# A change to a kernel

A Trainium2 kernel in raw Bass. Each change is traced through the code before it is run; then its result is given, and at the end why.

## The inputs

From the reference program:

~~~python
D_MODEL = 1024
BATCH = 1
SEQ = 2048
DEPTH = 1
DEC_BATCH = 8
DEC_SEQ = 8
PAST_LEN = 2048
PAGE_SIZE = 128
CONV_DIM = 1024
CONV_WIDTH = 3
N_HEADS = 8
N_KV_HEADS = 2
HEAD_DIM = 128
ATT_DIM = N_HEADS * HEAD_DIM
N_IDX_HEADS = 8
IDX_DIM = 64
TOPK_MAX = 256
Q_BLOCK = 128
EPS = 1e-6
NEG_INF = -1e30
kernel_name = "gated_conv_dsa_parallel_hybrid_step"
_drawn_inputs = setup_inputs
def setup_inputs(seed: int = 0) -> dict:
    key = jax.random.key(seed)
    ks = jax.random.split(key, 24)
    f32 = jnp.float32
    n_pages = PAST_LEN // PAGE_SIZE
    n_used = DEC_BATCH * n_pages
    n_phys = n_used + max(1, n_used // 4)
    p_cols = int(sum(_proj_sizes()))
    page_table = jax.random.permutation(ks[0], n_phys)[:n_used].reshape(DEC_BATCH, n_pages).astype(jnp.int32)
    nrm = lambda k, shape, s: jax.random.normal(k, shape, f32) * s
    return {
        "x_prompt": nrm(ks[1], (BATCH, SEQ, D_MODEL), 1.0),
        "x_sample": nrm(ks[2], (DEC_BATCH, DEC_SEQ, D_MODEL), 1.0),
        "c_prompt": nrm(ks[3], (BATCH, D_MODEL), 1.0),
        "c_sample": nrm(ks[4], (DEC_BATCH, D_MODEL), 1.0),
        "cache_k": nrm(ks[5], (DEPTH, n_phys, PAGE_SIZE, N_KV_HEADS, HEAD_DIM), 1.0),
        "cache_v": nrm(ks[6], (DEPTH, n_phys, PAGE_SIZE, N_KV_HEADS, HEAD_DIM), 1.0),
        "cache_kidx": nrm(ks[7], (DEPTH, n_phys, PAGE_SIZE, IDX_DIM), 1.0),
        "state_conv": nrm(ks[8], (DEPTH, DEC_BATCH, CONV_WIDTH - 1, CONV_DIM), 1.0),
        "page_table": page_table,
        "norm_g": 1.0 + nrm(ks[9], (DEPTH, D_MODEL), 0.05),
        "w_mod": nrm(ks[10], (DEPTH, D_MODEL, 3 * D_MODEL), 0.5 * D_MODEL ** -0.5),
        "b_mod": nrm(ks[11], (DEPTH, 3 * D_MODEL), 0.02),
        "w_in": nrm(ks[12], (DEPTH, D_MODEL, p_cols), D_MODEL ** -0.5),
        "conv_w": nrm(ks[13], (DEPTH, CONV_WIDTH, CONV_DIM), CONV_WIDTH ** -0.5),
        "q_norm": 1.0 + nrm(ks[14], (DEPTH, HEAD_DIM), 0.05),
        "k_norm": 1.0 + nrm(ks[15], (DEPTH, HEAD_DIM), 0.05),
        "w_proj_a": nrm(ks[16], (DEPTH, CONV_DIM, D_MODEL), CONV_DIM ** -0.5),
        "w_proj_b": nrm(ks[17], (DEPTH, ATT_DIM, D_MODEL), ATT_DIM ** -0.5),
        "w_out": nrm(ks[18], (DEPTH, D_MODEL, D_MODEL), D_MODEL ** -0.5),
    }
def setup_inputs(seed=0):
    import zlib
    import numpy as np
    out = dict(_drawn_inputs(seed))
    spreads = {}
    factors = {'cache_k': 6.474, 'cache_v': 5.188, 'cache_kidx': 5.534, 'q_norm': 8.0}
    for name, (base, spread) in spreads.items():
        noise = np.random.default_rng([zlib.crc32(name.encode()), seed]).standard_normal(out[name].shape)
        drawn = base * np.exp(spread * noise) if base else spread * noise
        out[name] = __import__('jax').numpy.asarray(drawn.astype(out[name].dtype))
    for name, factor in factors.items():
        out[name] = (out[name] * factor).astype(out[name].dtype)
    return out
~~~

## The kernel

This version passes the check below. Parts that the changes do not touch are left out, as marked.

~~~python
from contextlib import ExitStack
import numpy as np
import concourse.bass as bass
from concourse import mybir
F32, F32R = mybir.dt.float32, mybir.dt.float32r
BF16, F16 = mybir.dt.bfloat16, mybir.dt.float16
U32, I32 = mybir.dt.uint32, mybir.dt.int32
ALU = mybir.AluOpType
ACT = mybir.ActivationFunctionType
AX_X = mybir.AxisListType.X
P = 128
D = 1024
SEQ = 2048
NSEQ, NNEW = 8, 8
PAGE = 128
NPAGES = 16
PAST = NPAGES * PAGE
RUN = PAST // P
PER_PAGE = PAGE // RUN
HEADS, KV, HD = 8, 2, 128
IH, ID = 8, 64
# ... lines 22 to 24 left out
TILE = 512
TILES = SEQ // TILE
BLOCKS = TILE // P
# ... lines 28 to 35 stand in the diff
_at = 0
for _name, _size in SIZES:
    OFFSET[_name] = _at
    _at += _size
PROJ_A = [("ki", 0)] + [("qi", i) for i in range(IH // 2)] + [("q", h) for h in range(HEADS)] \
    + [("k", h) for h in range(KV)] + [("v", h) for h in range(KV)]
PROJ_B = [(n, f) for f in range(KC) for n in ("uh", "uc", "ub", "za")] \
# ... lines 43 to 46 left out
GEMMS = [(t, n, f) for t in range(TILES) for n, f in PROJ_A + PROJ_B + OUT_B + OUT_Y]
WEIGHTS = len(GEMMS) // TILES
# ... lines 49 to 55 left out
    def mark(self, *event):
        self.n += self.by
        self.values[event] = self.n
        return self.sem, self.by
    def at(self, *event):
        return self.sem, self.values[event] if self.known else 1
    def end(self):
        return self.sem, max(self.values.values(), default=1)
def program(nc, ins, outs, plan):
    known = bool(plan)
    ctx = ExitStack()
    def signal(name, by=1):
        return Signal(ctx.enter_context(nc.semaphore(name)), plan.setdefault(name, {}), known, by)
    banks = plan.setdefault("banks", {})
    def bank(*key):
        return banks[key] if known else 4
    base = (nc.sbuf_base + 63) // 64 * 64
    cursor = [base]
    def region(size):
        at = cursor[0]
        cursor[0] += (size + 63) // 64 * 64
        assert cursor[0] <= nc.sbuf_usable_end, (cursor[0], nc.sbuf_usable_end)
        return at
    def at(name, shape, dt, offset):
        return nc.alloc_sbuf_tensor_at(name, shape, dt, offset=offset)
    def own(name, shape, dt=F32):
        size = int(np.prod(shape[1:])) * (2 if dt in (BF16, F16) else 4)
        return at(name, shape, dt, region(size))
    rKT, rV, rKH, rKL = region(16384), region(16384), region(8192), region(8192)
    rH, rW, rB, rM, rS = region(32768), region(24576), region(32768), region(16384), region(32768)
    KT = at("KT", [P, KV, SEQ], F32, rKT)
    V = at("V", [P, SEQ // P, KV * HD], F32, rV)
# ... lines 88 to 107 left out
    SZB = at("SZB", [P, KC, TILE], F32, rB)
    GB = at("GB", [P, KC, TILE], F32, rB + 16384)
# ... lines 110 to 118 left out
    MW = [at(f"MW{i}", [P, KC, TILE], F32, a) for i, a in enumerate((rS, rS + 16384, rB + 16384, rKT))]
# ... lines 120 to 126 stand in the diff
    QLOW = [at(f"QLOW{i}", [P, 2, P], F32R, rT + 3 * 2048 + 2048 * i) for i in range(2)]
    QHIGH = [at(f"QHIGH{i}", [P, 2, P], F32R, rT + 3 * 2048 + 1024 + 2048 * i) for i in range(2)]
    rJ = region(4224)
# ... lines 130 to 135 left out
    ident = own("ident", [P, P])
    ones = own("ones", [P, P])
    COL = own("COL", [P, 58])
    MOD = own("MOD", [P, 24, 9])
    AM = own("AM", [P, KC, 9])
# ... lines 141 to 147 stand in the diff
    h_in = lambda t, k: HIN[t][k % len(HIN[t])]
# ... lines 149 to 156 left out
    RIN = small(84, 4).rearrange("p (u h) -> p u h", u=2)
# ... lines 158 to 211 left out
    sKPT = [at(f"sKPT{i}", [P, TILE], F32, a) for i, a in enumerate(
        [rW + 16384 + 2048 * i for i in range(4)] + [rB + 16384 + a for a in (2048, 4096, 10240, 12288)])]
# ... lines 214 to 219 stand in the diff
    C9 = at("C9", [9, D], F32, rM + 4096)
# ... lines 221 to 223 left out
    PIECE = own("PIECE", [P, 1], I32)
    TABLEF = own("TABLEF", [P, NSEQ])
    PIECEF = own("PIECEF", [P, 1])
    ROW = own("ROW", [P, NSEQ], U32)
    QROW = own("QROW", [P, 4, NSEQ], U32)
    QROWF = at("QROWF", [P, 4, NSEQ], F32, rGT)
    PS = ctx.enter_context(nc.psum_tensor("ps", [P, 8, TILE], F32))
    ps = [PS[:, i, :] for i in range(8)]
# ... lines 232 to 240 left out
    biased, conv_t, conv_store, constants_v, xs_mod = (
        signal(n) for n in ("biased", "conv_t", "conv_store", "constants_v", "xs_mod"))
# ... lines 243 to 255 left out
    PAGE_SLOT, PAGE_AHEAD, PAGE_STEP = [0, 1, 2, 3, 16, 17, 18], [None] * 7, [None] * 7
# ... lines 257 to 274 left out
    AFTER_PAGES = range(len(PROJ_A) + len(PROJ_B), len(PROJ_A) + len(PROJ_B) + 3)
    w_in_ = [signal(f"w_in{i}", 16) for i in range(3)]
    w_out = [signal(f"w_out{i}", 16) for i in range(3)]
# ... lines 278 to 286 stand in the diff
    k_out, ki_out, v_out, s_out = (signal(n, 16) for n in ("k_out", "ki_out", "v_out", "s_out"))
    constants = signal("constants")
# ... lines 289 to 297 left out
    product, evac = signal("product"), signal("evac")
    aux_done, root, kt_ready, w8_ready, a_done = (
        signal(n) for n in ("aux_done", "root", "kt_ready", "w8_ready", "a_done"))
    quad_root, quad_turned, quad_done = signal("quad_root"), signal("quad_turned"), signal("quad_done")
    idx_done, relu, scored, causal, mask = (signal(n) for n in ("idx_done", "relu", "scored", "causal", "mask"))
    kx_t, kx_high, kx_split, s_idx, s_sum, s_score_t = (
# ... lines 304 to 314 stand in the diff
    gated, y_t, y_sum = signal("gated"), signal("y_t"), signal("y_sum")
    s_bx_copy, s_kt, s_kt_act, s_kt_dve, s_qk, s_row_max, s_exp, s_pt, s_pt_copy, s_scaled, s_pv, s_turned, s_attn, s_logits = (
        signal(n) for n in ("s_bx_copy", "s_kt", "s_kt_act", "s_kt_dve", "s_qk", "s_row_max", "s_exp", "s_pt",
                            "s_pt_copy", "s_scaled", "s_pv", "s_turned", "s_attn", "s_logits"))
    s_kt_copy = lambda u, c, g: (s_kt_act if g % 2 == 0 else s_kt_dve).at(u, c, g)
# ... lines 320 to 325 stand in the diff
    def pieces(w):
# ... lines 327 to 335 left out
    UNITS = [(b, pr) for b in range(BLOCKS) for pr in range(HEADS // 2)]
    PT_USES = [(t, u, c) for t in range(TILES) for u, (b, pr) in enumerate(UNITS) for c in range((BLOCKS * t + b + 2) // 2)]
# ... lines 338 to 348 stand in the diff
            engine.wait_ge(*pv.at(*PT_USES[before]))
    scores = lambda t: SC0 if t == 0 else SC
    late_blocks = lambda t: (2, 3) if t == TILES - 1 else ()
    late_runs = lambda t, u: [(b, r) for b in late_blocks(t) for r in range(4) if u == 4 * (b - 2) + r]
# ... lines 353 to 368 left out
    def _(sp):
        def load_w(j):
            if j >= len(GEMMS):
                return
            if j >= 3:
                sp.wait_ge(*product.at(j - 3, last_part(GEMMS[j - 3][0])))
                if j - 3 < WEIGHTS:
                    sp.wait_ge(*w_out[j % 3].at(j - 3))
            if j < WEIGHTS:
                sp.dma_start(WR[j % 3][:, :, :], weights(*GEMMS[j])).then_inc(*w_in_[j % 3].mark(j))
            else:
                i = j % WEIGHTS
                if j < 2 * WEIGHTS:
                    sp.wait_ge(*w_out[i % 3].at(i))
                sp.dma_start(WLH[j % 3][:, :, :, :].bitcast(F32).rearrange("p l k n -> p (l k n)"), w_scratch[i]
                             ).then_inc(*w_in_[j % 3].mark(j))
# ... lines 385 to 419 left out
        for s in range(NSEQ):
            sp.dma_start(TABLE[:, s:s + 1], ins["page_table"][s].unsqueeze(1).to_broadcast([NPAGES, PER_PAGE]).unsqueeze(2),
                         allow_slow_non_contiguous=True).then_inc(*table_in.mark(s))
        def store_a(t, i):
            n, f = PROJ_A[i]
            r = slice(t * TILE, (t + 1) * TILE)
            if n == "ki":
                sp.wait_ge(*a_done.at(t, i, "P"))
                sp.dma_start(outs["kidx_prompt"][0, 0, r].rearrange("(b p) d -> p b d", p=P), KIO[:, :, :]
                             ).then_inc(*ki_out.mark(t))
            if n == "k":
                sp.wait_ge(*a_done.at(t, i, "P"))
                sp.dma_start(outs["k_prompt"][0, 0, r, f].rearrange("(b p) d -> p b d", p=P), KO[f][:, :, :]
# ... lines 433 to 440 stand in the diff
            if t == 0 and n in ("k", "v") and f == 1:
                sp.wait_ge(*a_done.at(t, i, "S"))
                name, src = ("k_sample", sKO) if n == "k" else ("v_sample", sV)
                sp.dma_start(outs[name][0].rearrange("s t h d -> (s t) (h d)"), src[:, :]).then_inc(*s_out.mark(n))
# ... lines 445 to 450 stand in the diff
                sp.wait_ge(*qk.at(t, u - 2))
            elif u == 0:
# ... lines 453 to 465 left out
        for t in range(TILES):
            first = t * (len(GEMMS) // TILES)
# ... lines 468 to 474 left out
            for i in range(len(PROJ_A) - 3, len(PROJ_A)):
# ... lines 476 to 483 stand in the diff
                    load_q(t, 0)
# ... lines 485 to 496 left out
            if t == 0:
                for i, j in enumerate(AFTER_PAGES):
# ... lines 499 to 502 left out
                    load_w(j)
# ... lines 504 to 509 stand in the diff
            if t + 1 < TILES:
                load_x(t + 1)
            j = first + len(PROJ_A) + len(PROJ_B)
            for f in range(KC):
                if f >= 2:
                    sp.wait_ge(*merged.at(t, f - 2, "P"))
                else:
                    sp.wait_ge(*pv.at(t, len(UNITS) - 1))
# ... lines 518 to 523 left out
            for f in range(KC):
                if f >= 2:
                    sp.wait_ge(*y_sum.at(t, f - 2, "P"))
                else:
                    sp.wait_ge(*merged.at(t, KC - 1, "P"))
# ... lines 529 to 532 left out
                    sp.dma_start(sXR[:, :], ins["x_sample"].rearrange("s t d -> (s t) d")).then_inc(*xs_in.mark())
                load_w(j + KC + f + 3)
# ... lines 535 to 540 stand in the diff
                sp.wait_ge(*y_sum.at(t, KC - 1, "S"))
                sp.dma_start(outs["y_sample"].rearrange("s t d -> (s t) d"), sYO[:, :]).then_inc(*s_out.mark("y"))
                sp.wait_ge(*conv_store.at("S"))
                sp.dma_start(outs["conv_sample"][0].rearrange("s w d -> (s w) d"), sCO[:, :]).then_inc(*s_out.mark("conv"))
        sp.wait_ge(*conv_store.at("P"))
        sp.dma_start(outs["conv_prompt"][0, 0], CO[:, :]).then_inc(*s_out.mark("last"))
# ... lines 547 to 549 left out
    def _(act):
        def link(ins_):
            ins_.then_inc(*act_step.mark(act_step.n))
            act.wait_ge(act_step.sem, act_step.n)
# ... lines 554 to 560 left out
        for a, n, src in ((0, 8, row("norm_g")), (8, 24, row("b_mod")),
                          (32, 24, ins["conv_w"][0].rearrange("w (k p) -> (w k) p", p=P)),
                          (56, 1, ins["q_norm"]), (57, 1, ins["k_norm"])):
# ... lines 564 to 599 left out
        def evac_a(t, i, j):
            n, f = PROJ_A[i]
            for p in parts(t):
                act.wait_ge(*product.at(j, p))
# ... lines 604 to 607 left out
                if n == "q" and p == "P":
                    if t or f >= 2:
                        act.wait_ge(*(q_out[f % 2].at(t, f - 2) if f >= 2 else q_out[f % 2].at(t - 1, HEADS - 2 + f)))
                    act.activation(paired(t, QO[f % 2][:, :]), src, ACT.Copy, scale=COL[:, 56:57])
                    if f >= 4:
# ... lines 613 to 618 stand in the diff
                if at_ >= STAGES[p]:
                    act.wait_ge(*a_done.at(t, STAGED[p][at_ - STAGES[p]], p))
# ... lines 621 to 627 left out
                else:
                    act.activation(paired(t, stage(i, p)), src, ACT.Copy).then_inc(*evac.mark(j, p))
# ... lines 630 to 816 left out
        def key_high(t, f):
            kv, cols = key_quarter(t, f)
# ... lines 819 to 824 left out
        def exponentials(t, u):
            w = width(BLOCKS * t + UNITS[u][0])
            for hh in range(2):
                act.wait_ge(*row_max.at(t, u, hh))
                row = LP[t][:, u % 2, hh, 0:w]
                act.activation(row, row, ACT.Exp, bias=NM[:, u % 2, hh:hh + 1],
                               accum_out=SUM[:, u % 2, hh:hh + 1]).then_inc(*expd.mark(t, u, hh))
        def copy_p(t, u, c):
            n = BLOCKS * t + UNITS[u][0] + 1
            act.wait_ge(*p_t.at(t, u, c))
            if u == 0 and c == 0:
                act.wait_ge(*ma_out[0].at(t, KC - 2))
# ... lines 837 to 844 stand in the diff
                    exponentials(t, u)
                if u + 2 < len(UNITS):
# ... lines 847 to 854 stand in the diff
                    if r == 3:
                        block_mask(t, b)
        def attn_high(t, ks):
            for k in ks:
                act.wait_ge(*attn_z.at(t, (BLOCKS - 1, k // 2)))
                if k == 0:
                    act.wait_ge(*(pv.at(t, len(UNITS) - 2) if t else s_pv.at(PAIRS[-1], 3)))
                act.activation(part(t, "BB", 0, k, "P"), paired(t, BBT[t][:, k, :]), ACT.Copy).then_inc(*bb_high.mark(t, k, "P"))
# ... lines 863 to 944 left out
    def _(pe):
        freed = {}
# ... lines 947 to 957 left out
        def mm(out, lhsT, rhs, start=True, stop=True, **more):
            return pe.matmul(out, lhsT, rhs, start=start, stop=stop, **more)
# ... lines 960 to 1244 left out
        def turn_p(t, u, c, b=None):
            n = BLOCKS * t + UNITS[u][0] + 1
            if b is None:
                b = 3 + ring["tr"] % 3
                ring["tr"] += 1
            banks["tr", t, u, c] = b
            claim(b)
            for kk in range(min(2, n - 2 * c)):
                for hh in range(2):
# ... lines 1254 to 1260 stand in the diff
                pe.wait_ge(*k_split.at(t, KC - 1))
# ... lines 1262 to 1278 left out
        def unit_logits(t, u):
            blk, pr = UNITS[u]
# ... lines 1281 to 1284 left out
            for hh in range(2):
# ... lines 1286 to 1291 left out
                mm(out, QLOW[u % 2][:, hh, :], KHIGH[:, pr // 2, 0:n], False, True).then_inc(*qk.mark(t, u, hh, 0))
                freed[b] = logits.at(t, u, hh, 0)
            qk.values[t, u] = qk.n
        def group_values(t, u, c):
# ... lines 1296 to 1321 stand in the diff
            for hh in range(2):
                ins_ = turn(ps[acc][:, 256 + hh * P:256 + (hh + 1) * P], OB[u % 2][:, hh * HD:(hh + 1) * HD])
            ins_.then_inc(*turned.mark(t, u))
            freed[acc] = attn_z.at(t, UNITS[u])
# ... lines 1326 to 1337 left out
        freed[4] = prep_c.at("rows")
        freed[5] = prep_c.at("c")
        freed[6] = prep_c.at("state")
# ... lines 1341 to 1358 left out
        freed[7] = mod_ready.at("AM", 1)
# ... lines 1360 to 1371 left out
        for t in range(TILES):
# ... lines 1373 to 1396 left out
            else:
                head_logits(t, 0)
                for u in range(len(UNITS)):
# ... lines 1400 to 1408 stand in the diff
                    turn_out(t, len(UNITS) - 1)
# ... lines 1410 to 1432 left out
    def _(dve):
        def link(ins_):
            ins_.then_inc(*dve_step.mark(dve_step.n))
            dve.wait_ge(dve_step.sem, dve_step.n)
        dve.wait_ge(*prep_t.at("rows"))
        link(dve.tensor_copy(COL[:, :], ps[4][:, 0:58]))
        dve.tensor_scalar(COL[:, 56:57], COL[:, 56:57], float(HD) ** -0.5, None, ALU.mult).then_inc(*prep_c.mark("rows"))
# ... lines 1440 to 1444 left out
        dve.memset(HALO[:, :, :], 0.0).then_inc(*constants_v.mark("halo"))
        dve.wait_ge(*constants.at("all"))
        for u in PAIRS:
            tokens = ident[0:NS, 2 * u * NNEW:2 * (u + 1) * NNEW].rearrange("p (s t) -> p s t", s=2)
            ins_ = dve.tensor_copy(sSEL[u // 2][:, u % 2, :].rearrange("p (s h t) -> p s h t", s=2, h=HEADS),
# ... lines 1450 to 1456 stand in the diff
            link(dve.tensor_copy(PIECEF[:, :], PIECE[:, :]))
            link(dve.tensor_scalar(TABLEF[:, :], TABLEF[:, :], float(PER_PAGE), PIECEF[:, 0:1], ALU.mult, ALU.add))
            for c in range(4):
# ... lines 1460 to 1466 stand in the diff
                    s, v, rt, r1, r2, n = SS, SV, RT, R1, R2, P
# ... lines 1468 to 1517 left out
        def item_a(t, i, j):
            n, f = PROJ_A[i]
            for p in parts(t):
# ... lines 1521 to 1551 left out
                elif i in NORMED[p]:
# ... lines 1553 to 1556 left out
                    if n == "k":
                        dst = KT[:, f, t * TILE:(t + 1) * TILE] if prompt else sKT[:, f, :]
                    else:
                        dst = sQT[:, :]
# ... lines 1561 to 1563 left out
                    else:
                        link(ins_)
                        dve.tensor_copy(sQ[:, :, f, :], s3(sQT[:, :])).then_inc(*a_done.mark(t, i, p))
                elif n == "v":
# ... lines 1568 to 1575 stand in the diff
                else:
# ... lines 1577 to 1581 left out
                    if f:
                        dve.wait_ge(*a_done.at(t, i - 1, p))
# ... lines 1584 to 1743 left out
        def both_attentions():
# ... lines 1745 to 1748 left out
            for s in range(len(UNITS) + LEAD + 2):
# ... lines 1750 to 1772 left out
                if c == 3 and u - 1 in PAIRS:
# ... lines 1774 to 1779 stand in the diff
            if u >= 2:
                dve.wait_ge(*pv.at(t, u - 2))
            if pr == 0:
# ... lines 1783 to 1788 stand in the diff
                                                    -3e38, ALU.add, ALU.max, PM[:, u % 2, hh, x:x + 1])
                    ins_.then_inc(*logits.mark(t, u, hh, c))
                dve.wait_ge(*logits.at(t, u, hh, runs[-1][0]))
                dve.tensor_reduce(NM[:, u % 2, hh:hh + 1], PM[:, u % 2, hh, 0:len(runs)], AX_X, ALU.max, negate=True
                                  ).then_inc(*row_max.mark(t, u, hh))
        def scale(t, u):
            dve.wait_ge(*pv.at(t, u))
            for hh in range(2):
                ins_ = dve.tensor_scalar(OB[u % 2][:, hh * HD:(hh + 1) * HD], ps[acc_bank(t, u)][:, hh * HD:(hh + 1) * HD],
                                         RIN[:, u % 2, hh:hh + 1], None, ALU.mult)
            ins_.then_inc(*scaled.mark(t, u))
# ... lines 1800 to 1811 stand in the diff
            mask_logits(t, 0)
# ... lines 1813 to 1832 stand in the diff
            if t and k == 1:
                dve.wait_ge(*pv.at(t, len(UNITS) - 1))
            dve.wait_ge(*bb_high.at(t, k, "P"))
            dve.tensor_tensor(part(t, "BB", 1, k, "P"), paired(t, BBT[t][:, k, :]), part(t, "BB", 0, k, "P").bitcast(F32), ALU.subtract).then_inc(*bb_low_dve.mark(t, k, "P"))
        def merge(t, f, j):
            for p in parts(t):
                x = (T if p == "P" else sT)[3 + f % 2][:, :]
                gate = (GB if p == "P" else sGB)[:, f, :]
# ... lines 1841 to 1846 left out
                link(dve.tensor_tensor(x, x, T[1 + f % 2][:, :] if p == "P" else sMA[:, f, :], ALU.add))
# ... lines 1848 to 1929 left out
    def _(pool):
        def link(ins_):
            ins_.then_inc(*pool_step.mark(pool_step.n))
            pool.wait_ge(pool_step.sem, pool_step.n)
        link(pool.memset(ident[:, :], 0.0))
# ... lines 1935 to 1941 stand in the diff
                pool.wait_ge(*w_high.at(j))
                pool.tensor_tensor(WL[j % 3][:, :, :], WR[j % 3][:, :, :], WH[j % 3][:, :, :].bitcast(F32), ALU.subtract
                                   ).then_inc(*w_split.mark(j))
        def gather(out, cache, s, sig):
            rows = cache.rearrange("n (c r) d -> (n c) (r d)", c=PER_PAGE)
# ... lines 1947 to 1953 stand in the diff
            gather(sKR[s % 2][:, :, :].rearrange("p i d -> p (i d)"), ins["cache_kidx"][0], s, kx_in[s % 2].mark(s))
        def gather_pages(n):
            what, u, c, e = PAGE_USES[n]
            slot = PAGE_SLOT[n]
# ... lines 1958 to 1961 left out
            elif n < 7:
                pool.wait_ge(*kx_dup.at(NSEQ - 1))
# ... lines 1964 to 1970 left out
            rows = ins["cache_" + what][0].rearrange("n (c r) h d -> (n c) (r h d)", c=4 * PER_PAGE)
# ... lines 1972 to 2001 left out
        def fill_future(t):
# ... lines 2003 to 2011 left out
            if t == 0:
# ... lines 2013 to 2017 left out
                pool.affine_select(out=v, in_=v, compare_op=ALU.is_ge, fill=NEG, base=NNEW - 1, pattern=[[NNEW, NSEQ], [0, NNEW]],
                                   channel_multiplier=-1).then_inc(*causal.mark(t, "S"))
# ... lines 2020 to 2033 left out
        def convolve(f, j):
            for p in parts(t):
                x = [a[:, :] for a in (T if p == "P" else sT)]
                pool.wait_ge(*taps.at(t, f, p))
                link(pool.tensor_tensor(x[0], x[0], x[2], ALU.add))
                link(pool.tensor_tensor(x[0], x[0], x[1], ALU.add))
# ... lines 2040 to 2046 stand in the diff
                pool.wait_ge(*ba_high.at(t, f, p))
# ... lines 2048 to 2055 left out
                pool.tensor_tensor(x if p == "P" else sMA[:, f, :], x, g, ALU.mult).then_inc(*gate_mul.mark(t, f, p))
        def key_low(t, f):
            kv, cols = key_quarter(t, f)
# ... lines 2059 to 2061 left out
        def whole_keys(t):
            pool.wait_ge(*qk.at(t, len(UNITS) - 1))
            for f in range(KC):
                kv, cols = key_quarter(t, f)
# ... lines 2066 to 2092 left out
        for t in range(TILES):
# ... lines 2094 to 2099 left out
            for i in range(len(PROJ_B)):
# ... lines 2101 to 2103 left out
                if j + 2 not in AFTER_PAGES:
# ... lines 2105 to 2110 stand in the diff
                    gather_pages((i - SAMPLE_ITEMS - 4) // 4)
# ... lines 2112 to 2127 left out
            else:
# ... lines 2129 to 2134 stand in the diff
                for k in (0, 2, 4, 6):
# ... lines 2136 to 2142 left out
            for f in range(KC):
# ... lines 2144 to 2149 stand in the diff
        "norm_g", "w_mod", "b_mod", "w_in", "conv_w", "q_norm", "k_norm", "w_proj_a", "w_proj_b", "w_out"]
_OUTS = [("y_prompt", (1, SEQ, D)), ("y_sample", (NSEQ, NNEW, D)), ("k_prompt", (1, 1, SEQ, KV, HD)),
# ... lines 2152 to 2154 left out
def declare(nc, arrays):
    ins = {n: nc.dram_tensor("in_" + n, a.shape, mybir.dt.from_np(a.dtype), kind="ExternalInput").ap() for n, a in arrays.items()}
    outs = {n: nc.dram_tensor("out_" + n, shape, F32, kind="ExternalOutput").ap() for n, shape in _OUTS}
# ... lines 2158 to 2169 left out
~~~

## The check

Each version is built for the chip and then run in the instruction-level simulator with its race detector on. The run must end, and the outputs must be finite and agree with the reference within bounds. A version can fail by a data race, a semaphore race, a deadlock, NaN or inf, wrong values, a read of memory that it has not written, or a refusal by the build. The simulator fills memory that was never written with NaN and refuses most reads of bytes that still belong to an earlier tile. The race detector takes semaphore waits and drains, with what follows from them, as order. Queue order serves between TensorE's matmuls and transposes, except in the row-tile case below; on another engine it does not order a compute instruction's write after an earlier compute instruction's read, whatever the distance. It also counts as data races, when nothing orders them, two engines on one PSUM bank and 32-partition quadrant, reads included; two matmuls from different row tiles of one tiling mode into one bank and quadrant; and two Pool instructions in which different Q7 cores both read or both write the same 16 partitions, the cores being counted from each operand's start partition. A wait on an engine's compute instruction covers its earlier compute instructions. Most reads of SBUF or PSUM bytes last written under another tensor's name are refused, padding included.

## Change 1, to the kernel above

~~~diff
--- before.py
+++ after.py
@@ -28,8 +28,6 @@
 KC = D // P
 NS = NSEQ * NNEW
 STEPS = 28
-ACT_COPIES = 3
-LATE_COPIES = SEQ // (2 * P)
 SIZES = [("uh", 1024), ("ub", 1024), ("uc", 1024), ("za", 1024), ("q", 1024), ("k", 256), ("v", 256),
          ("qi", 512), ("ki", 64), ("wi", 8), ("zb", 1024), ("ga", 1024), ("gb", 1024)]
 OFFSET = {}
@@ -120,7 +118,8 @@
     MCHUNKS = 3 * D // TILE
     MORDER = [0, 2, 1, 3, 4, 5]
     mod_place = lambda q: MORDER.index(q)
-    U = own("U", [P, TILE + 2])
+    rU = region(4 * (TILE + 2))
+    U = at("U", [P, TILE + 2], F32, rU)
     rT = region(5 * 2048)
     T = [at(f"T{i}", [P, TILE], F32, rT + 2048 * i) for i in range(5)]
     QU = [at(f"QU{i}", [P, 2, P], F32, rT + 3 * 2048 + 2048 * i) for i in range(2)]
@@ -141,7 +140,8 @@
     WI = own("WI", [P, BLOCKS, IH])
     RQ = own("RQ", [P, BLOCKS, HEADS])
     HALO = own("HALO", [P, KC, 2])
-    SMALL = own("SMALL", [P, 96])
+    rSM = region(4 * 96)
+    SMALL = at("SMALL", [P, 96], F32, rSM)
     PFX = own("PFX", [P, TILE])
     MROW = [PFX, T[1]]
     HIN = [[T[3][:, :], T[4][:, :], T[2][:, :], U[:, 0:TILE]]] + [[T[3][:, :], T[4][:, :]]] * (TILES - 1)
@@ -214,6 +214,20 @@
     sPT = [at(f"sPT{i}", [P, 4, P], F32, a) for i, a in enumerate((rT, rT + 2048, rT + 4096, rS + 29440))]
     sPTN = at("sPTN", [NS, P], F32, rS + 31488)
     sXR = at("sXR", [NS, D], F32, rM + 4096)
+    VR = at("VR", [P, SEQ // P, KV * HD], F32R, rV)
+    VL_SLOT = lambda t, h: (t + 1 + h) % 3
+    VL = [[at(f"VL{t}{h}", [P, 8, KV * HD], F32R, rW + 8192 * VL_SLOT(t, h)) for h in range(2)] for t in range(TILES)]
+    VO = [at(f"VO{i}", [P, TILE], F32, rB + 24576 + 2048 * (1 + i)) for i in range(2)]
+    VH0 = [at(f"VH0{i}", [P, TILE], F32R, rB + 24576 + 2048 * (1 + i)) for i in range(2)]
+    VLO = [at(f"VLO{i}", [P, TILE], F32R, a) for i, a in enumerate((rB + 24576 + 2048 * 3, rB + 16384 + 2048 * 2))]
+    VLO0 = [at(f"VLO0{i}", [P, TILE], F32R, a) for i, a in enumerate((rB + 24576 + 2048 * 3, rB + 24576))]
+    PTH = [at(f"PTH{i}", [P, TILE], F32R, rT + 2048 * i) for i in range(3)]
+    PTW = [at(f"PTW{i}", [P, TILE], F32, a) for i, a in enumerate((rJ, rJ + 2048, rU))]
+    PTL = [at(f"PTL{i}", [P, TILE], F32R, a) for i, a in enumerate((rJ, rJ + 2048, rU))]
+    R4 = [SMALL[:, 88 + 4 * i:92 + 4 * i] for i in range(2)]
+    SMALLR = at("SMALLR", [P, 96], F32R, rSM)
+    DG = at("DG", [P, 4, P], F32R, rKH + 6144)
+    TB = [at(f"TB{i}", [P, 256], F32, rKL + 6144 + 1024 * i) for i in range(2)]
     PT = [[at(f"PT{i}", [P, TILE], F32, rM + 8192 + 2048 * i) for i in range(3)]] + [T[0:3]] * (TILES - 1)
     BBT = [SZB] + [BB] * (TILES - 1)
     ROWS = at("ROWS", [58, P], F32, rT)
@@ -278,9 +292,9 @@
     q_in = [signal(f"q_in{i}", 16) for i in range(2)]
     ma_in = [signal(f"ma_in{i}", 16) for i in range(2)]
     xr_in = [signal(f"xr_in{i}", 16) for i in range(2)]
-    table_in, table_row, piece, kx_dup = signal("table_in", 16), signal("table_row"), signal("piece"), signal("kx_dup")
+    table_in, kx_dup = signal("table_in", 16), signal("kx_dup")
     kx_in = [signal(f"kx_in{i}", 16) for i in range(2)]
-    pg_in = [signal(f"pg_in{i}", 16) for i in range(19)]
+    pg_in = {i: signal(f"pg_in{i}", 16) for i in sorted(set(PAGE_SLOT))}
     q_out = [signal(f"q_out{i}", 16) for i in range(2)]
     ma_out = [signal(f"ma_out{i}", 16) for i in range(2)]
     y_out = [signal(f"y_out{i}", 16) for i in range(2)]
@@ -304,11 +318,14 @@
         signal(n) for n in ("kx_t", "kx_high", "kx_split", "s_idx", "s_sum", "s_score_t"))
     u_ready, taps, conv, ba_high, ba_ready, gate_mul = (
         signal(n) for n in ("u_ready", "taps", "conv", "ba_high", "ba_ready", "gate_mul"))
-    qk, logits, row_max, expd, p_t, p_copy, p_copy_a, pv, scaled, turned, attn_z = (
-        signal(n) for n in ("qk", "logits", "row_max", "expd", "p_t", "p_copy", "p_copy_a", "pv", "scaled", "turned", "attn_z"))
+    qk, logits, row_max, expd, p_t, p_copy_a, pv, scaled, turned, attn_z = (
+        signal(n) for n in ("qk", "logits", "row_max", "expd", "p_t", "p_copy_a", "pv", "scaled", "turned", "attn_z"))
     k_high, k_split, k_whole = (signal(n) for n in ("k_high", "k_split", "k_whole"))
     q_high, q_split = signal("q_high"), signal("q_split")
     gb_out, gb_in = signal("gb_out", 16), [signal(f"gb_in{i}", 16) for i in range(2)]
+    v_low, diag, p_raw, p_low_dve, p_low_pool = (
+        signal(n) for n in ("v_low", "diag", "p_raw", "p_low_dve", "p_low_pool"))
+    vl_out, vl_in = signal("vl_out", 16), [signal(f"vl_in{i}", 16) for i in range(2)]
     bb_high, bb_low_pool, bb_low_dve = signal("bb_high"), signal("bb_low_pool"), signal("bb_low_dve")
     bb_ready_at = lambda t, k, p: (bb_low_dve if p == "P" and k % 2 else bb_low_pool).at(t, k if p == "P" else 0, p)
     merged, mg_ready = signal("merged"), signal("mg_ready")
@@ -320,6 +337,7 @@
     q_scratch = nc.dram_tensor("q_scratch", [TILES, P, HEADS, TILE], F32).ap()
     gb_scratch = nc.dram_tensor("gb_scratch", [TILES, KC, P, TILE], F32).ap()
     ma_scratch = nc.dram_tensor("ma_scratch", [TILES, KC, P, TILE], F32).ap()
+    vl_scratch = nc.dram_tensor("vl_scratch", [P, SEQ // P, KV * HD], F32).ap()
     w_scratch = nc.dram_tensor("w_scratch", [WEIGHTS, P, 2 * KC * P], F32).ap()
     def width(i):
         return (i + 1) * P
@@ -338,11 +356,12 @@
     PT_NUMBER = {use: n for n, use in enumerate(PT_USES)}
     p_use = lambda *use: PT_NUMBER[use]
     p_slot = lambda *use: PT_NUMBER[use] % 3
-    on_act = lambda t, u, c: c < (LATE_COPIES if late_runs(t, u) else ACT_COPIES)
     unit_groups = lambda t, u: (BLOCKS * t + UNITS[u][0] + 2) // 2
     acc_bank = lambda t, u: 6 + u % 2 if t else 4
     in_units = lambda k: 0 <= k < len(UNITS)
-    p_copied = lambda t, u, c: (p_copy_a if on_act(t, u, c) else p_copy).at(t, u, c)
+    low_on_pool = lambda t, u, c: c % 4 == 3 and u < len(UNITS) - 2
+    p_low = lambda t, u, c: (p_low_pool if low_on_pool(t, u, c) else p_low_dve).at(t, u, c)
+    p_read = lambda t, u, c: (p_raw if low_on_pool(t, u, c) else p_low_dve).at(t, u, c) if t else p_copy_a.at(t, u, c)
     def p_free(engine, t, u, c):
         before = p_use(t, u, c) - 3
         if before >= 0 and PT_USES[before][0] == t:
@@ -433,8 +452,8 @@
                              ).then_inc(*k_out.mark(t, f))
             if n == "v":
                 sp.wait_ge(*a_done.at(t, i, "P"))
-                sp.dma_start(outs["v_prompt"][0, 0, r, f].rearrange("(b p) d -> p b d", p=P),
-                             V[:, BLOCKS * t:BLOCKS * (t + 1), f * HD:(f + 1) * HD]).then_inc(*v_out.mark(t, f))
+                src = VO[f][:, :].rearrange("p (b d) -> p b d", b=BLOCKS) if t else V[:, 0:BLOCKS, f * HD:(f + 1) * HD]
+                sp.dma_start(outs["v_prompt"][0, 0, r, f].rearrange("(b p) d -> p b d", p=P), src).then_inc(*v_out.mark(t, f))
             if n == "q":
                 sp.wait_ge(*evac.at(t * WEIGHTS + i, "P"))
                 sp.dma_start(q_scratch[t, :, f], QO[f % 2][:, :]).then_inc(*q_out[f % 2].mark(t, f))
@@ -445,6 +464,18 @@
             if t == 0 and n == "ki":
                 sp.wait_ge(*a_done.at(t, i, "S"))
                 sp.dma_start(outs["kidx_sample"][0].rearrange("s t d -> (s t) d"), sKIO[:, :]).then_inc(*s_out.mark(n))
+        def store_vl(t, f):
+            sp.wait_ge(*v_low.at(t, f))
+            if t:
+                dst, src = vl_scratch[:, BLOCKS * t:BLOCKS * (t + 1), f * HD:(f + 1) * HD], VLO[f]
+            else:
+                dst, src = vl_scratch[:, 2 * f:2 * f + 2, :], VLO0[f]
+            sp.dma_start(dst, src[:, :].bitcast(F32).rearrange("p (b d) -> p b d", b=dst.shape[1])).then_inc(*vl_out.mark(t, f))
+        def load_vl(t, h):
+            sp.wait_ge(*product.at(WEIGHTS * t + len(PROJ_A) + len(PROJ_B) - 2 + h, "P"))
+            sp.wait_ge(*vl_out.at(t, 1))
+            n = min(8, BLOCKS * (t + 1) - 8 * h)
+            sp.dma_start(VL[t][h][:, 0:n, :].bitcast(F32), vl_scratch[:, 8 * h:8 * h + n, :]).then_inc(*vl_in[h].mark(t))
         def load_q(t, u):
             b, pr = UNITS[u]
             if u >= 2:
@@ -476,8 +507,13 @@
                 store_a(t, i)
             for i in range(len(PROJ_B)):
                 j = first + len(PROJ_A) + i
-                if j + 3 not in AFTER_PAGES:
+                h = i - (len(PROJ_B) - 2)
+                if t and h >= 0 and BLOCKS * (t + 1) > 8 * h:
+                    load_vl(t, h)
+                elif j + 3 not in AFTER_PAGES:
                     load_w(j + 3)
+                if t and i in (3, 4):
+                    store_vl(t, i - 3)
                 if j + 2 not in AFTER_PAGES:
                     store_w(j + 2)
                 if i == len(PROJ_B) - 4:
@@ -504,6 +540,11 @@
             if t == 0:
                 store_w(AFTER_PAGES[0])
                 store_w(AFTER_PAGES[1])
+            else:
+                sp.wait_ge(*pv.at(t, len(UNITS) - 1))
+                for h in range(2):
+                    if BLOCKS * (t + 1) > 8 * h:
+                        load_w(first + len(PROJ_A) + len(PROJ_B) + 1 + h)
             sp.wait_ge(*(k_whole.at(t) if t + 1 < TILES else qk.at(t, len(UNITS) - 1)))
             load_gate(t, 0)
             load_gate(t, 1)
@@ -535,6 +576,8 @@
                 store_w(j + KC + f + 2)
                 if f >= 2:
                     store_y(t, f - 2)
+                if t == 0 and f in (5, 7):
+                    store_vl(t, f // 2 - 2)
             for f in range(KC - 2, KC):
                 store_y(t, f)
             if t == 0:
@@ -613,6 +656,7 @@
                         act.wait_ge(*aux_done.at(t, "quad", f // 4 - 1))
                     elif t and f == 0:
                         act.wait_ge(*k_out.at(t - 1, 1))
+                        act.wait_ge(*vl_out.at(t - 1, 1))
                     act.activation(paired(t, QSQ[f % 4][:, :]), src, ACT.Square).then_inc(*evac.mark(j, p))
                     continue
                 at_ = STAGED[p].index(i)
@@ -837,8 +881,10 @@
                 act.wait_ge(*ma_out[1].at(t, KC - 1))
             p_free(act, t, u, c)
             m = 256 * min(2, n - 2 * c)
-            act.activation(PT[t][p_slot(t, u, c)][:, 0:m], ps[bank("tr", t, u, c)][:, 0:m], ACT.Copy
-                           ).then_inc(*p_copy_a.mark(t, u, c))
+            src, slot = ps[bank("tr", t, u, c)][:, 0:m], p_slot(t, u, c)
+            act.activation((PTH if t else PT[t])[slot][:, 0:m], src, ACT.Copy).then_inc(*p_copy_a.mark(t, u, c))
+            if t and low_on_pool(t, u, c):
+                act.activation(PTW[slot][:, 0:m], src, ACT.Copy).then_inc(*p_raw.mark(t, u, c))
         def attend(t):
             for u in range(len(UNITS) + 1):
                 if u < len(UNITS):
@@ -847,8 +893,7 @@
                     query_high(t, u + 2)
                 if u < len(UNITS):
                     for c in range(unit_groups(t, u)):
-                        if on_act(t, u, c):
-                            copy_p(t, u, c)
+                        copy_p(t, u, c)
                 if u == len(UNITS) - 1:
                     attn_high(t, range(KC - 2))
                 for b, r in late_runs(t, u - 1):
@@ -1254,7 +1299,7 @@
                     k = 2 * c + kk
                     ins_ = turn(ps[b][:, (2 * kk + hh) * P:(2 * kk + hh + 1) * P], LP[t][:, u % 2, hh, k * P:(k + 1) * P])
             ins_.then_inc(*p_t.mark(t, u, c))
-            freed[b] = p_copied(t, u, c)
+            freed[b] = p_read(t, u, c)
         def head_logits(t, u):
             blk, pr = UNITS[u]
             if u == 0:
@@ -1296,26 +1341,52 @@
             blk, pr = UNITS[u]
             n = BLOCKS * t + blk + 1
             acc = acc_bank(t, u)
-            pe.wait_ge(*p_copied(t, u, c))
+            pe.wait_ge(*(p_low(t, u, c) if t else p_copy_a.at(t, u, c)))
             if c == 0:
                 claim(acc)
+            head = slice((pr // 2) * HD, (pr // 2 + 1) * HD)
+            slot = p_slot(t, u, c)
             for kk in range(min(2, n - 2 * c)):
                 k = 2 * c + kk
+                if t:
+                    if u == 0 and k in (0, 8):
+                        pe.wait_ge(*vl_in[k // 8].at(t))
+                        pe.wait_ge(*v_low.at(t, 1))
+                    cols = slice(2 * kk * P, 2 * (kk + 1) * P)
+                    out = ps[acc][:, 0:256]
+                    mm(out, VR[:, k, head], PTH[slot][:, cols], k == 0, False, skip_group_check=True)
+                    mm(out, VR[:, k, head], PTL[slot][:, cols], False, False, skip_group_check=True)
+                    ins_ = mm(out, VL[t][k // 8][:, k % 8, head], PTH[slot][:, cols], False, k == n - 1, skip_group_check=True)
+                    continue
                 for hh in range(2):
-                    ins_ = mm(ps[acc][:, hh * HD:(hh + 1) * HD], PT[t][p_slot(t, u, c)][:, (2 * kk + hh) * P:(2 * kk + hh + 1) * P],
-                              V[:, k, (pr // 2) * HD:(pr // 2 + 1) * HD], k == 0 and hh == 0, k == n - 1, skip_group_check=True)
+                    ins_ = mm(ps[acc][:, hh * HD:(hh + 1) * HD], PT[t][slot][:, (2 * kk + hh) * P:(2 * kk + hh + 1) * P],
+                              V[:, k, head], k == 0 and hh == 0, k == n - 1, skip_group_check=True)
             ins_.then_inc(*pv.mark(t, u, c))
             pv.values[t, u] = pv.n
         def head_values(t, u):
             groups = unit_groups(t, u)
-            if u == len(UNITS) - 1:
+            last = u == len(UNITS) - 1
+            if last:
                 for hh in range(2):
                     pe.wait_ge(*expd.at(t, u, hh))
                 turn_p(t, u, 0)
+            turn_p(t, u, 1)
             for c in range(groups):
-                if c + 1 < groups:
-                    turn_p(t, u, c + 1)
+                if c + 2 < groups:
+                    turn_p(t, u, c + 2)
+                if last and c == groups - 1:
+                    lengths(t, u)
                 group_values(t, u, c)
+            if last:
+                freed[acc_bank(t, u)] = attn_z.at(t, UNITS[u])
+        def lengths(t, u):
+            acc = acc_bank(t, u)
+            pe.wait_ge(*diag.at(t, u))
+            for part_ in range(2):
+                ins_ = mm(ps[acc][:, 256:512], ones[:, :].bitcast(F32R), DG[:, 2 * part_:2 * part_ + 2, :].rearrange("p h q -> p (h q)"),
+                          part_ == 0, part_ == 1, skip_group_check=True)
+            ins_.then_inc(*turned.mark(t, u))
+            freed[acc] = attn_z.at(t, UNITS[u])
         def turn_out(t, u):
             acc = acc_bank(t, u)
             pe.wait_ge(*scaled.at(t, u))
@@ -1400,9 +1471,8 @@
                     if u + 1 < len(UNITS):
                         head_logits(t, u + 1)
                     if u:
-                        turn_out(t, u - 1)
+                        lengths(t, u - 1)
                     head_values(t, u)
-                turn_out(t, len(UNITS) - 1)
             for f in range(KC):
                 if t == 0 and f == 0:
                     products(j, steps=range(0, 2))
@@ -1450,7 +1520,7 @@
                                    tokens.unsqueeze(2).to_broadcast([NS, 2, HEADS, NNEW]))
         ins_.then_inc(*constants_v.mark("sel"))
         def page_rows():
-            dve.wait_ge(*piece.at())
+            dve.wait_ge(*constants.at("piece"))
             dve.wait_ge(*table_in.at(NSEQ - 1))
             dve.tensor_copy(TABLEF[:, :], TABLE[:, :])
             link(dve.tensor_scalar(PIECE[:, :], PIECE[:, :], PER_PAGE - 1, None, ALU.bitwise_and))
@@ -1460,7 +1530,7 @@
                 ins_ = dve.tensor_scalar(QROWF[:, c, :], TABLEF[:, :], 4.0, float(c), ALU.mult, ALU.add)
             link(ins_)
             dve.tensor_copy(QROW[:, :, :], QROWF[:, :, :])
-            dve.tensor_copy(ROW[:, :], TABLEF[:, :]).then_inc(*table_row.mark())
+            dve.tensor_copy(ROW[:, :], TABLEF[:, :]).then_inc(*constants_v.mark("rows"))
         def norm(t):
             for p in parts(t):
                 if p == "P":
@@ -1568,8 +1638,8 @@
                     dve.wait_ge(*aux_done.at(t, i, p))
                     b = bank("aux", t, i, p)
                     if prompt:
-                        ins_ = dve.tensor_copy(V[:, BLOCKS * t:BLOCKS * (t + 1), f * HD:(f + 1) * HD],
-                                               ps[b][:, :].rearrange("p (b d) -> p b d", b=BLOCKS))
+                        dst = VO[f][:, :].rearrange("p (b d) -> p b d", b=BLOCKS) if t else V[:, 0:BLOCKS, f * HD:(f + 1) * HD]
+                        ins_ = dve.tensor_copy(dst, ps[b][:, :].rearrange("p (b d) -> p b d", b=BLOCKS))
                     else:
                         ins_ = dve.tensor_copy(sV[:, f * HD:(f + 1) * HD], ps[b][0:NS, 0:HD])
                     ins_.then_inc(*a_done.mark(t, i, p))
@@ -1774,6 +1844,14 @@
                     sample_sum(u - 1)
             attn_low(0, 5)
             attn_low(0, 7)
+        def probabilities_low(t, u, c):
+            if low_on_pool(t, u, c):
+                return
+            m = 256 * min(2, BLOCKS * t + UNITS[u][0] + 1 - 2 * c)
+            slot = p_slot(t, u, c)
+            dve.wait_ge(*p_copy_a.at(t, u, c))
+            dve.tensor_tensor(PTL[slot][:, 0:m], ps[bank("tr", t, u, c)][:, 0:m], PTH[slot][:, 0:m].bitcast(F32), ALU.subtract
+                              ).then_inc(*p_low_dve.mark(t, u, c))
         def mask_logits(t, u):
             blk, pr = UNITS[u]
             runs = pieces(width(BLOCKS * t + blk))
@@ -1783,6 +1861,8 @@
                 dve.wait_ge(*(biased if blk in index_blocks(t) else causal).at(t, blk))
             for hh in range(2):
                 for x, (c, n) in enumerate(runs):
+                    if t and u and hh and x == len(runs) - 1:
+                        probabilities_low(t, u - 1, 0)
                     dve.wait_ge(*qk.at(t, u, hh, c))
                     ins_ = dve.tensor_tensor_reduce(LP[t][:, u % 2, hh, c:c + n], ps[bank("qk", t, u, hh, c)][:, 0:n],
                                                     scores(t)[:, blk, c:c + n], RQ[:, blk, 2 * pr + hh:2 * pr + hh + 1],
@@ -1800,12 +1880,23 @@
         def finish(t, u):
             blk, pr = UNITS[u]
             dve.wait_ge(*turned.at(t, u))
-            dve.tensor_tensor(BBT[t][:, 2 * pr:2 * pr + 2, blk * P:(blk + 1) * P],
-                              ps[acc_bank(t, u)][:, 256:512].rearrange("p (h q) -> p h q", h=2),
-                              SZB[:, 2 * pr:2 * pr + 2, blk * P:(blk + 1) * P], ALU.mult).then_inc(*attn_z.mark(t, UNITS[u]))
+            gate = SZB[:, 2 * pr:2 * pr + 2, blk * P:(blk + 1) * P]
+            halves = lambda ap: ap.rearrange("p (h q) -> p h q", h=2)
+            right = halves(ps[acc_bank(t, u)][:, 256:512])
+            if t:
+                dve.wait_ge(*pv.at(t, u))
+                left = halves(ps[acc_bank(t, u)][:, 0:256])
+                link(dve.tensor_tensor(halves(TB[u % 2][:, :]), right, gate, ALU.mult))
+                right, gate = left, halves(TB[u % 2][:, :])
+            dve.tensor_tensor(BBT[t][:, 2 * pr:2 * pr + 2, blk * P:(blk + 1) * P], right, gate, ALU.mult
+                              ).then_inc(*attn_z.mark(t, UNITS[u]))
         def unit_sum(t, u):
             dve.wait_ge(*expd.at(t, u, 1))
             link(dve.reciprocal(RIN[:, u % 2, :], SUM[:, u % 2, :]))
+            if t:
+                a = 88 + 4 * (u % 2)
+                link(dve.tensor_copy(SMALLR[:, a:a + 2], RIN[:, u % 2, :]))
+                dve.tensor_tensor(R4[u % 2][:, 2:4], RIN[:, u % 2, :], R4[u % 2][:, 0:2], ALU.subtract).then_inc(*scaled.mark(t, u))
         def attend(t):
             dve.wait_ge(*gate_mul.at(t, KC - 1, "P"))
             dve.wait_ge(*evac.at(len(GEMMS) // TILES * t + len(PROJ_A) + len(PROJ_B) - 1, last_part(t)))
@@ -1813,20 +1904,18 @@
             for u in range(len(UNITS)):
                 if u + 1 < len(UNITS):
                     mask_logits(t, u + 1)
+                else:
+                    probabilities_low(t, u, 0)
+                groups = unit_groups(t, u)
+                for c in (1, 2):
+                    probabilities_low(t, u, c)
                 unit_sum(t, u)
                 if u:
                     finish(t, u - 1)
-                n = BLOCKS * t + UNITS[u][0] + 1
-                for c in range((n + 1) // 2):
-                    if on_act(t, u, c):
-                        continue
-                    dve.wait_ge(*p_t.at(t, u, c))
-                    p_free(dve, t, u, c)
-                    m = 256 * min(2, n - 2 * c)
-                    dve.tensor_copy(PT[t][p_slot(t, u, c)][:, 0:m], ps[bank("tr", t, u, c)][:, 0:m]).then_inc(*p_copy.mark(t, u, c))
+                for c in range(3, groups):
+                    probabilities_low(t, u, c)
                 for b, r in late_runs(t, u):
                     choose(t, scores(t)[:, b, 0:width(BLOCKS * t + b)], P, b, b, r)
-                scale(t, u)
             attn_low(t, 1)
             finish(t, len(UNITS) - 1)
         def attn_low(t, k):
@@ -1935,7 +2024,7 @@
         pool.affine_select(out=ident[:, :], in_=ident[:, :], compare_op=ALU.not_equal, fill=1.0, base=0,
                            pattern=[[-1, P]], channel_multiplier=1).then_inc(*constants.mark("ident"))
         pool.memset(EPSC, EPS)
-        pool.iota(PIECE[:, :], [[0, 1]], base=0, channel_multiplier=1).then_inc(*piece.mark())
+        pool.iota(PIECE[:, :], [[0, 1]], base=0, channel_multiplier=1).then_inc(*constants.mark("piece"))
         pool.memset(ones[:, :], 1.0).then_inc(*constants.mark("all"))
         def split_low(j):
             if j < WEIGHTS:
@@ -1947,7 +2036,7 @@
             pool.indirect_dma_start(out, None, rows, bass.IndirectOffsetOnAxis(ap=ROW[:, s:s + 1], axis=0)).then_inc(*sig)
         def gather_index_keys(s):
             if s == 0:
-                pool.wait_ge(*table_row.at())
+                pool.wait_ge(*constants_v.at("rows"))
                 pool.wait_ge(*mod_mm.at(MCHUNKS - 1))
             if s >= 2:
                 pool.wait_ge(*kx_dup.at(s - 2))
@@ -2040,7 +2129,40 @@
                 link(pool.tensor_tensor(x[0], x[0], x[3], ALU.mult))
                 pool.wait_ge(*evac.at(j, p))
                 pool.tensor_tensor(x[0], x[0], x[4], ALU.mult).then_inc(*conv.mark(t, f, p))
+        def value_halves(t, f):
+            pool.wait_ge(*a_done.at(t, PROJ_A.index(("v", f)), "P"))
+            four = lambda ap: ap.rearrange("p (b d) -> p b d", b=BLOCKS)
+            place = VR[:, BLOCKS * t:BLOCKS * (t + 1), f * HD:(f + 1) * HD]
+            link(pool.tensor_copy(place, four(VO[f][:, :])))
+            pool.tensor_tensor(four(VLO[f][:, :]), four(VO[f][:, :]), place.bitcast(F32), ALU.subtract).then_inc(*v_low.mark(t, f))
+        def first_value_halves(f):
+            if f == 0:
+                pool.wait_ge(*pv.at(0, len(UNITS) - 1))
+                pool.wait_ge(*v_out.at(0, 1))
+                pool.wait_ge(*merged.at(0, KC - 1, "P"))
+            two = lambda ap: ap.rearrange("p (b d) -> p b d", b=2)
+            whole, high = V[:, 2 * f:2 * f + 2, :], two(VH0[f][:, :])
+            link(pool.tensor_copy(high, whole))
+            link(pool.tensor_tensor(two(VLO0[f][:, :]), whole, high.bitcast(F32), ALU.subtract))
+            pool.tensor_copy(VR[:, 2 * f:2 * f + 2, :], high.bitcast(F32)).then_inc(*v_low.mark(0, f))
+        def diagonals(t, u):
+            pool.wait_ge(*scaled.at(t, u))
+            if u:
+                pool.wait_ge(*turned.at(t, u - 1))
+            pool.tensor_tensor(DG[:, :, :], ident[:, :].unsqueeze(1).to_broadcast([P, 4, P]),
+                               R4[u % 2].unsqueeze(2).to_broadcast([P, 4, P]), ALU.mult).then_inc(*diag.mark(t, u))
+        def probabilities_low(t, u, c):
+            if not low_on_pool(t, u, c):
+                return
+            m = 256 * min(2, BLOCKS * t + UNITS[u][0] + 1 - 2 * c)
+            slot = p_slot(t, u, c)
+            pool.wait_ge(*p_raw.at(t, u, c))
+            pool.tensor_tensor(PTL[slot][:, 0:m], PTW[slot][:, 0:m], PTH[slot][:, 0:m].bitcast(F32), ALU.subtract
+                               ).then_inc(*p_low_pool.mark(t, u, c))
         def branch_low(f):
+            if t and f == 2:
+                pool.wait_ge(*vl_out.at(t, 1))
+                pool.wait_ge(*v_out.at(t, 1))
             if t == 0 and f == KC - 2:
                 pool.wait_ge(*kx_t.at(NSEQ - 1, 3))
             for p in parts(t):
@@ -2105,6 +2227,9 @@
                     split_low(j + 2)
                 if t == 0 and i % 2 and i // 2 + 2 < NSEQ:
                     gather_index_keys(i // 2 + 2)
+                if t and i == 0:
+                    value_halves(t, 0)
+                    value_halves(t, 1)
                 if i == (SAMPLE_ITEMS + 3 if t == 0 else 1):
                     fill_future(t)
                 if t == 0 and i >= SAMPLE_ITEMS + 4 and i % 4 == 0 and (i - SAMPLE_ITEMS - 4) // 4 < 7:
@@ -2129,6 +2254,10 @@
                 for u in range(len(UNITS)):
                     if u + 2 < len(UNITS):
                         query_low(t, u + 2)
+                    for c in range(unit_groups(t, u)):
+                        probabilities_low(t, u, c)
+                        if c == min(3, unit_groups(t, u) - 1):
+                            diagonals(t, u)
                     if u == len(UNITS) - 2 and t + 1 < TILES:
                         whole_keys(t)
             if t:
@@ -2144,6 +2273,8 @@
                 split_low(j + 2)
                 if t + 1 < TILES:
                     h_low(t + 1, f)
+                if t == 0 and f in (2, 4):
+                    first_value_halves(f // 2 - 1)
                 j += 1
     ctx.close()
 _INS = ["x_prompt", "x_sample", "c_prompt", "c_sample", "cache_k", "cache_v", "cache_kidx", "state_conv", "page_table",
~~~

### Trace

1. The diff in order:
 - Constants: `ACT_COPIES` and `LATE_COPIES` go.
 - `U` and `SMALL` keep their size but get bases `rU` and `rSM`.
 - New aliases: `VR` on rV, `VL` on rW, `VO`/`VH0`/`VLO`/`VLO0` in rB, `PTH` on T[0:3], `PTW`/`PTL` on rJ and rU, `R4` as slices of `SMALL` columns 88..95, `SMALLR` on rSM, `DG` in rKH, `TB` in rKL.
 - Signals: `table_row` and `piece` fold into `constants_v` and `constants`; `pg_in` becomes a dictionary; `p_copy` goes; v_low, diag, p_raw, p_low_* and vl_* are new.
 - SP: `v_prompt` is stored from `VO`; `store_vl` and `load_vl` use DRAM `vl_scratch`; two weight loads move after the attention.
 - ACT: all P copies move here, into `PTH`, plus `PTW` for Pool groups.
 - PE: three value products per key block, `lengths` replaces `turn_out` for t>0, and turns run two groups ahead.
 - DVE: low parts, `unit_sum` writes `SMALLR` and `R4`, `finish` takes two products, and `scale` is not called for t>0.
 - Pool: value splits, `diagonals`, low parts.

2. Constants and signals. `constants` is marked "ident", "piece", "all" on one engine in issue order, so `constants.at("piece")` is met by the iota or a later Pool mark. `sorted(set(PAGE_SLOT))` covers the slots used. At t=0 a unit has at most (3+2)//2 = 2 groups, so the removed DVE copy (c at 3 or more) was never needed there, and `p_copy_a` serves.

3. Slots. Do `PTH`/`PTL` overwrite operands still read by PE? `copy_p` calls `p_free(act, ...)`, which waits on `pv` of use n-3. For t=1, u=0, c=0 no earlier use exists in that tile. For (0,0,3) a unit at block 0 has (4+0+2)//2 = 3 groups, so the next use is (1,0,0), slot 0, and it waits on `pv` of (0,0). At t=3, block 3 has (12+3+2)//2 = 8 groups; c=3 and c=7 go to Pool while u<14. DVE writes `PTL` after `p_copy_a`, which follows that `pv` wait, so it is ordered.

4. Names on these slots. ACT writes `PTW[slot]`, Pool reads `PTW` and writes `PTL` over it, PE reads `PTL`. `PTH` is read as `PTH[slot].bitcast(F32)`, the same tensor. `VR` is read through `place.bitcast(F32)`, and `VLO` is stored through its own name. Each reader uses the last writer's name.

5. Turn order as a deadlock. Can PE turning two groups ahead wait on a DVE step that waits on PE? For a middle unit u, `turn_p(t, u, 2)` precedes group 0. Its bank is freed by `p_read` of three uses before, which belongs to an earlier group already handled. DVE does low parts 0, 1, 2, then `unit_sum(u)`, then `finish(u-1)`. PE issues `lengths(u-1)` before `head_values(u)`. That needs `diag(u-1)`, which Pool issues after `scaled(u-1)` and the low part of c=3. No visible edge closes a cycle. The body of `head_logits`, which turns group 0 of earlier units, is left out.

6. Reuse of `R4`. Does `unit_sum(u)` overwrite values that `diagonals(u-2)` still reads? DVE ran `finish(u-2)` in trip u-1, behind `turned(u-2)`; PE marked that after `diag(u-2)`. This closes the overwrite.

7. Names on `R4`. `unit_sum` at t=1, u=0 has a=88:
 `link(dve.tensor_copy(SMALLR[:, a:a + 2], RIN[:, u % 2, :]))`
 then
 `dve.tensor_tensor(R4[u % 2][:, 2:4], RIN[:, u % 2, :], R4[u % 2][:, 0:2], ALU.subtract)`.
 `SMALLR = at("SMALLR", [P, 96], F32R, rSM)` is a separate tensor, while `R4 = [SMALL[:, 88 + 4 * i:92 + 4 * i] ...]` carries the name SMALL. Is the read of columns 88..89 under the name that last wrote them? The copy wrote bytes 352..359 of each partition's region as SMALLR, and the subtract reads them as SMALL. The `link` orders completion but does not change the name. The check refuses most reads of bytes last written under another tensor's name. No printed line rewrites those columns as SMALL between the two. Every split in step 4 used a bitcast of the written tensor; this one does not.

8. The same bytes are read again in `diagonals`, through `R4[u % 2].unsqueeze(2)`, all four columns, two of them last written as SMALLR. This is a second instance.

9. Accumulation in `lengths`. The output is `ps[acc][:, 256:512]`, with start at `part_ == 0`. For u<15 it is issued after all groups of that unit, whose sums are already complete in columns 0:256, so clearing bits loses nothing. For u=15, `if last and c == groups - 1: lengths(t, u)` comes before `group_values(t, u, c)`. At t=1, block 3 has n=8 and 4 groups; groups 0..2 (k=0..5) are summed in columns 0:256. The Trainium skill's PSUM page says that a `first_mm` matmul clears the written bits of the whole 2 KiB bank over the quadrants it writes, and that a later matmul without the flag overwrites where the bit is clear. The next product, k=6 with start False, therefore replaces the sum of k=0..5. Only keys 6 and 7 remain for heads 6 and 7 of block 3. `skip_group_check=True` does not keep the bits. This is a value error at t=1, 2 and 3.

10. Banks and operands. `finish` for t>0 waits on both `turned` and `pv`, so DVE reads the accumulator bank after PE's marked matmuls. Each of its two products has one PSUM input, the other being `gate` or `TB` in SBUF. `diagonals` and the Pool low parts touch SBUF only, so Pool does not meet PSUM. `ones[:, :].bitcast(F32R)` is an exact 1.0; whether the builder accepts it is not shown.

11. `load_vl`. The slots are (t+1+h)%3: at t=1, h=0 gives slot 2; at t=3, slots 1 and 2. Each load waits for the product of PROJ_B item len-2+h and for `vl_out(t, 1)`. PE waits on `vl_in` at k=0 and k=8, and on `v_low`. Loads at t=1 bring n=8 blocks, exactly the k=0..7 read. The two displaced weight loads come after `pv` of the last unit. The numbering of weight slots at the end of PROJ_B is partly left out.

12. Weighing. Two faults stand in printed lines and hold on every schedule: the cross-name read in `unit_sum` at t=1, u=0, and the cleared accumulation for u=15 of the same tile. The first stops the run at the read, before the last unit's values exist and long before outputs are compared. The forecast is a refusal of the `R4[u % 2][:, 0:2]` read; were that read tolerated, wrong attention values for the last unit of tiles 1 to 3 would follow.

Verdict before the run: it reads memory that it has not written, or goes out of bounds (chance of passing: 4 in 100).

### Result

The version read memory that it had not written, or went out of bounds.

~~~text
RuntimeError: Attempt to read data for sbuf tensor SMALL_126 (id: 83) accessed memory that's potentially conflicting with
  - SMALLR_248 (line 78, 
~~~

## Trying a fix

Steps 7 and 8 name it: the message's SMALL_126 (id 83) is read through `R4` where SMALLR_248 wrote last; the message is cut after "line 78,". `R4` must carry the writer's name. Step 9's cleared sum is a second fault behind it, mended by dropping the start flag in `lengths`.

~~~diff
--- before.py
+++ after.py
@@ -225,6 +225,6 @@
     PTW = [at(f"PTW{i}", [P, TILE], F32, a) for i, a in enumerate((rJ, rJ + 2048, rU))]
     PTL = [at(f"PTL{i}", [P, TILE], F32R, a) for i, a in enumerate((rJ, rJ + 2048, rU))]
-    R4 = [SMALL[:, 88 + 4 * i:92 + 4 * i] for i in range(2)]
     SMALLR = at("SMALLR", [P, 96], F32R, rSM)
+    R4 = [SMALLR[:, 88 + 4 * i:92 + 4 * i].bitcast(F32) for i in range(2)]
     DG = at("DG", [P, 4, P], F32R, rKH + 6144)
     TB = [at(f"TB{i}", [P, 256], F32, rKL + 6144 + 1024 * i) for i in range(2)]
@@ -1385,5 +1385,5 @@
             for part_ in range(2):
                 ins_ = mm(ps[acc][:, 256:512], ones[:, :].bitcast(F32R), DG[:, 2 * part_:2 * part_ + 2, :].rearrange("p h q -> p (h q)"),
-                          part_ == 0, part_ == 1, skip_group_check=True)
+                          False, part_ == 1, skip_group_check=True)
             ins_.then_inc(*turned.mark(t, u))
             freed[acc] = attn_z.at(t, UNITS[u])
~~~

Both writes and both reads of columns 88 to 95 now go under SMALLR, with the subtraction still in F32. In `lengths`, the start at k == 0 has cleared the whole bank, so the first product overwrites columns 256:512 and the second adds, while columns 0:256 keep their sum. The risk is the left-out use of rKH, rKL and rU beside `DG`, `TB` and `PTL`, which the first stop may have hidden. A pass is somewhat likelier than not. Chance of passing: 60 in 100.

The patched version passed the check.

The pass confirms the cure for the refused read. In the `R4` hunk the program does the same as before, on the same bytes and in the same order, so it satisfies the name rule and only quiets the check; it mends nothing that a chip would meet. The patched version carried both hunks, so the pass does not prove that the `lengths` hunk was needed. Moving `lengths` behind the last `group_values` would also keep the sum. The patched version was not run on a chip.

## Why change 1 failed

The check's own rule decides the case: most reads of bytes last written under another tensor's name are refused, this one among them, however well `link` orders the two instructions. Before the change `SMALL` was the only tensor printed on its bytes.

By the code a chip would not be harmed by this fault: the address is the same and `link` waits for the copy before the subtract. Not run on a chip.

The trace in hindsight. The forecast was right. Step 7 decided it: bytes 352 to 359 and t=1, u=0 recount correctly.

Step 3, "the next use is (1,0,0), slot 0, and it waits on `pv` of (0,0)", holds for tile 1 if (1,0,0) means unit 1, block 0, group 0. In the order (t, u, c) of the code that use is (1,1,0), use 27, and it waits on (1,0,0), use 24, for which `p_free` itself waits on nothing.

Step 5, "and the low part of c=3": with 3 groups, as at t=1 blocks 0 and 1, `diagonals` follows c=2. The pass shows no deadlock, though step 5 rested on the left-out part of `head_logits`.

Step 9, "This is a value error at t=1, 2 and 3", follows from the Trainium skill's PSUM page, by which the flag clears the whole bank's bits. No run bears it out: the first stopped at the refused read, and the patched version no longer sets the flag in `lengths`. Step 12 rests on the same claim.

The pass settles the `ones` bitcast of step 10.

Step 1, "`v_prompt` is stored from `VO`" and "all P copies move here, into `PTH`", holds for t>0 only: tile 0 stores from `V` and copies into `PT`.

Step 11, "The two displaced weight loads", and step 1, "two weight loads move after the attention": at t=1 only h=0 is displaced, since 8 > 8 fails for h=1; two are displaced at t=2 and 3.

To carry over. When a change puts a second tensor over bytes that already have a name, here an F32R tensor over an F32 region, check that each read goes through the tensor that last wrote those bytes, or its bitcast. This check refuses most reads under the other name however well the accesses are ordered.
